# A change to a kernel

A Trainium2 kernel in raw Bass. Each change is traced through the code before it is run; then its result is given, and at the end why.

## The inputs

From the reference program:

~~~python
D_MODEL = 1024
BATCH = 1
SEQ = 1024
DEPTH = 2
N_META = 16
HEAD_DIM = 64
RWKV_HEADS = 8
RWKV_WIDTH = RWKV_HEADS * HEAD_DIM
DECAY_LORA = 64
ICLR_LORA = 64
GATE_LORA = 160
GN_EPS = 64e-5
MLA_HEADS = 8
QK_NOPE_DIM = 64
QK_ROPE_DIM = 32
V_HEAD_DIM = 64
Q_LORA_RANK = 256
KV_LORA_RANK = 256
ROPE_THETA = 10000.0
ATTN_BLOCK = 128
MLA_WIDTH = MLA_HEADS * V_HEAD_DIM
D_FF = 2816
CONV_WIDTH = 3
N_BRANCHES = 2
RWKV_COLS = 3 * RWKV_WIDTH + DECAY_LORA + ICLR_LORA + GATE_LORA
MLA_COLS = Q_LORA_RANK + KV_LORA_RANK + QK_ROPE_DIM
GATE_COLS = N_BRANCHES * D_MODEL
IN_COLS = RWKV_COLS + MLA_COLS + GATE_COLS
DEEPNORM_ALPHA = float((2 * DEPTH) ** 0.25)
DEEPNORM_BETA = float((8 * DEPTH) ** -0.25)
LN_EPS = 1e-5
RMS_EPS = 1e-6
kernel_name = "hybrid_rwkv7_mla_convffn_deepnorm"
~~~

The reference program's inputs, by name, type and shape:

~~~text
x: float32 [1, 1024, 1024]
meta_tokens: float32 [16, 1024]
ln_in_g: float32 [1024]
ln_in_b: float32 [1024]
w_in: float32 [2, 1024, 4416]
mu_shift: float32 [2, 1824]
w0: float32 [2, 512]
w_lora_up: float32 [2, 64, 512]
a0: float32 [2, 512]
a_lora_up: float32 [2, 64, 512]
g_lora_up: float32 [2, 160, 512]
k_k: float32 [2, 512]
k_a: float32 [2, 512]
r_k: float32 [2, 8, 64]
lnx_g: float32 [2, 512]
lnx_b: float32 [2, 512]
q_norm_g: float32 [2, 256]
w_uq: float32 [2, 256, 768]
kv_norm_g: float32 [2, 256]
w_uk: float32 [2, 256, 512]
w_uv: float32 [2, 256, 512]
w_proj_rwkv: float32 [2, 512, 1024]
w_proj_mla: float32 [2, 512, 1024]
w_out: float32 [2, 1024, 1024]
ln1_g: float32 [2, 1024]
ln1_b: float32 [2, 1024]
w_up: float32 [2, 1024, 5632]
conv_w: float32 [2, 3, 5632]
conv_b: float32 [2, 5632]
w_down: float32 [2, 2816, 1024]
ln2_g: float32 [2, 1024]
ln2_b: float32 [2, 1024]
~~~

## The kernel

This version passes the check below. Parts that the changes do not touch are left out, as marked.

~~~python
import itertools
import math
from contextlib import ExitStack
import concourse.bass as bass
from concourse import mybir
F32 = mybir.dt.float32
F32R = mybir.dt.float32r
ACT = mybir.ActivationFunctionType
ALU = mybir.AluOpType
AX = mybir.AxisListType
P = 128
DM = 1024
# ... lines 13 to 15 left out
DEPTH = 2
KD = DM // P
NB = 3
NW = 348
TP = NB * NW
# ... lines 21 to 39 left out
FT = FF // P
# ... lines 41 to 47 left out
ALPHA = float((2 * DEPTH) ** 0.25)
# ... lines 49 to 57 left out
    def __init__(self, sem, credit=0, step=1):
        self.sem, self.credit, self.step = sem, credit, step
    def of(self, n):
        return n * self.step + self.credit * self.step
# ... lines 62 to 65 left out
        self.sem, self.names, self.per, self.at = sem, list(names), len(names), 0
# ... lines 67 to 69 left out
    def did(self, ins, name):
        assert self.names[self.at] == name, (self.names[self.at], name)
        self.at = (self.at + 1) % self.per
        ins.then_inc(self.sem, 1)
    def of(self, i, name, back=0):
        value = i * self.per + (1 - back) * self.per + self.names.index(name) + 1
        assert not isinstance(value, int) or value > 0, (i, name, back)
        return value
# ... lines 78 to 86 left out
        self.block = self.block_cm.__enter__()
# ... lines 88 to 94 left out
def build(nc, a, out):
    ds = bass.ds
    cursor = [0]
    def place(name, shape, dt, at):
        n = 4
        for s in shape[1:]:
            n *= s
        t = nc.alloc_sbuf_tensor_at(name, shape, dt, offset=at)
        cursor[0] = at + (n + 31) // 32 * 32
        return t
    def after(name, shape, dt=F32):
        return place(name, shape, dt, cursor[0])
    cursor[0] = 16512
    h_hi = after("h_hi", [P, KD, TP], F32R)
    low_tiles_at = cursor[0]
    h_lo = after("h_lo", [P, KD, TP], F32R)
    w_at = cursor[0]
    w_raw = [after(f"w_raw{i}", [P, 1024]) for i in range(2)]
    w_hi = [after(f"w_hi{i}", [P, 1024], F32R) for i in range(2)]
    w_lo = [after(f"w_lo{i}", [P, 1024], F32R) for i in range(2)]
# ... lines 115 to 121 left out
    consts = after("consts", [P, 5])
# ... lines 123 to 126 left out
    pset = [psum[:, 0:NB, 0:NW], psum[:, NB:2 * NB, 0:NW]]
# ... lines 128 to 147 left out
    def product(bank, kt, lhs_hi, lhs_lo, rhs_hi, rhs_lo, ready=None):
        last = None
        for k in range(kt):
            if ready is not None:
                ready(k)
            passes = ((lhs_hi, rhs_hi), (lhs_hi, rhs_lo), (lhs_lo, rhs_hi))
            for q, (w, x) in enumerate(passes):
                for n in range(NB):
                    last = nc.tensor.matmul(bank[:, n, :], w(k), x(k)[:, nrange(n)],
                                            start=(k == 0 and q == 0),
                                            stop=(k == kt - 1 and q == 2))
        return last
# ... lines 160 to 173 left out
        for _ in range(n):
# ... lines 175 to 182 left out
    def load_unit(sp, u, s, loaded, split, parts):
        sp.wait_ge(split.sem, split.of(u - 1))
        for view, src in parts:
            sp.dma_start(view(w_raw[s]), src).then_inc(loaded[s].sem, 16)
    def split_unit(pool, u, s, loads, loaded, hi_done, split, free, width=1024):
        pool.wait_ge(loaded[s].sem, loaded[s].of(loads))
        pool.wait_ge(*free)
        nc.gpsimd.tensor_tensor(w_hi[s][:, 0:width], w_raw[s][:, 0:width], consts[:, 4:5].broadcast_to([P, width]), ALU.mult).then_inc(hi_done.sem, 1)
        pool.wait_ge(hi_done.sem, hi_done.of(u + 1))
        nc.gpsimd.tensor_tensor(w_lo[s][:, 0:width], w_raw[s][:, 0:width], w_hi[s][:, 0:width],
                                ALU.subtract).then_inc(split.sem, 1)
    def split_next(pool, u, hi_done, lo_done, width=1024):
        nc.gpsimd.tensor_tensor(w_hi[u][:, 0:width], w_raw[u][:, 0:width], consts[:, 4:5].broadcast_to([P, width]), ALU.mult).then_inc(hi_done, 1)
        pool.wait_ge(hi_done, u + 1)
        nc.gpsimd.tensor_tensor(w_lo[u][:, 0:width], w_raw[u][:, 0:width], w_hi[u][:, 0:width], ALU.subtract).then_inc(lo_done, 1)
        pool.wait_ge(lo_done, u + 1)
    def stream(s5):
        loaded0, loaded1, hi_done, split, used = s5
        return ((Count(loaded0, 0, 16), Count(loaded1, 0, 16)), Count(hi_done), Count(split, 2), Count(used, 2))
    def kview(kt, w=P):
        return lambda raw: raw[:, 0:kt * w].rearrange("p (k n) -> p k n", k=kt)
    def wtile(slot, kt, w=P, off=0):
        return lambda k: slot[:, k * w + off:k * w + off + P]
# ... lines 206 to 208 left out
    def hk(t):
        return lambda k: t[:, k, :]
# ... lines 211 to 218 left out
    cursor[0] = base + 4 * (TP + 1) + 12
# ... lines 220 to 255 left out
    with Phase(nc, "const_loaded", "inv_loaded", "act_steps", "dve_steps", "pool_steps", "pe_tr", "pe_rows", "rows_loaded", "first0_in", "first1_in", "ident_in", "first_up", "diag_zero", "diag_in",
# ... lines 257 to 264 left out
        def _(sp):
# ... lines 266 to 268 left out
            for i in range(1, NC):
                sp.dma_start(tok[:, i, :], a["x"][0, i * CH - META:(i + 1) * CH - META, :]).then_inc(tok_loaded[i], 16)
                if i == 5:
                    for u in range(2):
                        sp.dma_start(kview(KD)(w_raw[u]), first_unit(0, u)).then_inc(first_in[u], 16)
            sp.wait_ge(dves.sem, dves.of(0, f"zero{DEPTH - 1}"))
            for n in range(DEPTH):
# ... lines 276 to 291 left out
                sp.dma_start(kview(KD)(w_raw[n]), first_unit(0, 2 + n)).then_inc(first_in[n], 16)
# ... lines 293 to 342 left out
        def _(act):
# ... lines 344 to 363 left out
            for g, chunks in enumerate(in_groups):
                c0, n = chunks[0], len(chunks)
                for k in range(KD):
# ... lines 367 to 370 left out
                    acts.did(nc.scalar.activation(hst[m % 4][:, 0:n * CH], psum[:, 6 + k % 2 if g else k, 0:n * CH], ACT.Identity,
                                                  bias=inv[:, KD + k:KD + k + 1], scale=inv[:, k:k + 1]), f"aff{g}_{k}")
# ... lines 373 to 402 left out
        def _(pe):
# ... lines 404 to 417 left out
            def first(n, k):
                pe.wait_ge(pools.sem, pools.of(0, f"lo{n}_{k}"))
                for u in range(2):
                    w_h, w_l_ = wtile(w_hi[u], KD)(k), wtile(w_lo[u], KD)(k)
# ... lines 422 to 468 left out
    def layer(l):
        w_in_v = a["w_in"][l].rearrange("(k p) n -> p k n", p=P)
        vecs = vecs_of[l]
        cursor[0] = base
# ... lines 473 to 496 left out
        cursor[0] = pair_at
# ... lines 498 to 503 left out
        with Phase(nc, "raw0_loaded", "raw1_loaded", "hi_done", "split", "used", "act_steps", "dve_steps", "pe_tile",
# ... lines 505 to 507 left out
            hi_done, split, used = sm[2:5]
# ... lines 509 to 515 left out
            def _(sp):
# ... lines 517 to 521 left out
                sp.dma_start(corner[full, rest], a["c_causal"][0:1, CH - n:CH].broadcast_to([CH, n])).then_inc(corner_in, 16)
# ... lines 523 to 575 left out
            def _(pool):
                for n in range(2):
                    nc.gpsimd.tensor_tensor(w_hi[n][:, :], w_raw[1 - n][:, :], consts[:, 4:5].broadcast_to([P, 1024]), ALU.mult).then_inc(hi_done, 1)
                    pool.wait_ge(hi_done, n + 1)
                    nc.gpsimd.tensor_tensor(w_lo[n][:, :], w_raw[1 - n][:, :], w_hi[n][:, :], ALU.subtract).then_inc(split, 1)
            @block.tensor
            def _(pe):
                def tile(u, t):
                    if u >= 3:
                        pe.wait_ge(split, u - 2)
                    product(pset[t % 2], KD, wtile(w_hi3[u % 3], KD), wtile(w_lo3[u % 3], KD), hk(h_hi), hk(h_lo)).then_inc(used, 1)
# ... lines 587 to 628 left out
            def _(act):
# ... lines 630 to 634 left out
                def rms(t, n, name, bias):
                    act.wait_ge(pe_tile, n)
                    if n == 2:
                        act.wait_ge(dves.sem, dves.of(0, "n1"))
# ... lines 639 to 697 left out
        cursor[0] = rwkv_base
# ... lines 699 to 728 left out
        pe_n, act_n, dve_n = ["S0_0", "S0_1"], ["exp0_0", "exp0_1"], []
# ... lines 730 to 746 left out
        with Phase(nc, "pe_steps", "act_steps", "dve_steps", "qk00_in", "qk01_in", "qk10_in", "qk11_in", "v00_in", "v01_in", "v10_in", "v11_in", "y0_stored", "pads",
# ... lines 748 to 760 left out
            def _(sp):
# ... lines 762 to 780 left out
                for u in range(2):
                    sp.dma_start(kview(KD)(w_raw[u]), w_in_v[:, :, 3 * RW + u * P:3 * RW + (u + 1) * P]).then_inc(next_in, 16)
# ... lines 783 to 947 left out
        cursor[0] = rwkv_base
# ... lines 949 to 954 left out
        cursor[0] = rwkv_base
# ... lines 956 to 971 left out
        with Phase(nc, "raw0_loaded", "raw1_loaded", "hi_done", "split", "used", "act_pre", "dve_pre",
                   "act_steps", "dve_steps", "out0", "next_in",
                   "lora_in", "first0_in", "first1_in", "first_hi", "first_lo", "lora_up") as (block, sm):
            loaded, hi_done, split, used = stream(sm[0:5])
# ... lines 976 to 982 left out
            def _(sp):
                split.give(sp)
                sp.sem_inc(split.sem, 2)
# ... lines 986 to 995 left out
                for s in range(2):
                    sp.wait_ge(split.sem, split.of(nt + s + 1))
                    sp.dma_start(kview(KD)(w_raw[s]), w_in_v[:, :, GATE0 + s * P:GATE0 + (s + 1) * P]).then_inc(first_in[s], 16)
# ... lines 999 to 1001 left out
            def _(pool):
                used.give(pool)
                pool.sem_inc(hi_done.sem, 2)
                with pool.Fori(0, nt // 2) as i:
                    for s in range(2):
                        split_unit(pool, i * 2 + (2 + s), s, i + 1, loaded, hi_done, split, (used.sem, used.of(i * 2 + (1 + s))))
# ... lines 1008 to 1011 left out
            def _(pe):
                def tile(u, s):
                    pe.wait_ge(split.sem, split.of(u + 1))
                    product(pset[s], KD, wtile(w_hi[s], KD), wtile(w_lo[s], KD), hk(h_hi), hk(h_lo)).then_inc(used.sem, 1)
# ... lines 1016 to 1076 left out
        cursor[0] = gate_end
        gst = [after(f"gst{i}", [P, TP]) for i in range(2)]
        rest_at = cursor[0]
        cursor[0] = rwkv_base
# ... lines 1081 to 1085 left out
        cursor[0] = rest_at
# ... lines 1087 to 1106 left out
        pe_n, act_n, dve_n = [], ["sq0"], []
# ... lines 1108 to 1123 left out
        with Phase(nc, "raw0_loaded", "raw1_loaded", "pe_steps", "act_steps", "dve_steps",
# ... lines 1125 to 1135 left out
            def _(sp):
                def weights(u):
                    if u >= 3:
                        sp.wait_ge(dves.sem, dves.of(0, f"lo{u - 2}"))
                    sp.dma_start(kview(KD)(w_raw[u % 2]), w_in_v[:, :, GATE0 + u * P:GATE0 + (u + 1) * P]).then_inc(raw_in[u % 2].sem, 16)
# ... lines 1141 to 1407 left out
        cursor[0] = rwkv_base
        cursor[0] = chunks_end
# ... lines 1410 to 1414 left out
        cursor[0] = w_at
# ... lines 1416 to 1428 left out
        pe_n, act_n, dve_n = [], [], []
# ... lines 1430 to 1439 left out
        with Phase(nc, "pe_steps", "act_steps", "dve_steps", "chunk0_in", "chunk1_in", "chunk2_in", "inv0_in", "inv1_in", "zeros") as (block, sm):
# ... lines 1441 to 1615 left out
            def _(dve):
# ... lines 1617 to 1653 left out
                def spread(c, m, dst):
                    src = xc[c % 2][:, m, :, :].unsqueeze(2).broadcast_to([CH, HEADS, NBL, SB])
                    dves.did(tt(dst[c % 2][:, :, :].rearrange("p h (b s) -> p h b s", b=NBL), src,
                                diag.rearrange("p (b s) -> p b s", b=NBL).unsqueeze(1).broadcast_to([CH, HEADS, NBL, SB]), ALU.mult), f"{('xe', 'xte')[m]}{c}")
                def state_update(c):
# ... lines 1659 to 1663 left out
                    for e in range(2):
                        rows, cols = slice(e * HD, (e + 1) * HD), slice(e * HD, (e + 1) * HD)
                        mine(f"h{c}a{e}")
                        dves.did(tt(st_bd[rows, :, cols], st_bd[rows, :, cols], decay[rows, :, c:c + 1].broadcast_to([HD, RT, HD]), ALU.mult), f"h{c}b{e}")
# ... lines 1668 to 1697 left out
        TOP = 229344 - 4 * KD * TP
        cursor[0] = rwkv_base + (4 * RT * TP + 31) // 32 * 32
# ... lines 1700 to 1705 left out
        y_hi = place("y_hi", [P, RT, TP], F32R, TOP)
        y_lo = place("y_lo", [P, RT, TP], F32R, TOP + 4 * RT * TP)
        grs = place("grs", [P, RT, TP], F32, TOP + 4 * RT * TP)
        grows = slice(ROPE, ROPE + G1)
        z = place("z", [P, KD, TP], F32, base)
        m_lo = place("m_lo", [P, KD, TP], F32R, base)
# ... lines 1712 to 1714 left out
        low_at = cursor[0]
        assert gn_end <= low_at
        gbuf = [after(f"gbuf{i}", [P, TP]) for i in range(2)]
        mt = after("mt", [P, TP])
        assert cursor[0] <= TOP, (cursor[0], TOP)
        m_hi = place("m_hi", [P, KD, TP], F32R, TOP)
        acc = place("acc", [P, KD, TP], F32, mid_at)
# ... lines 1722 to 1731 stand in the diff
        lsq_end = cursor[0]
        PAIR = 4 * TD
        dw_bytes = 4 * KF * P
        def pieces(name, n, at):
            his = place(f"{name}_hi", [P, n, TD], F32R, at)
            los = place(f"{name}_lo", [P, n, TD], F32R, at + n * PAIR)
            raws = place(f"{name}_raw", [P, n, TD], F32, at + n * PAIR)
            return [(his[:, i, :], los[:, i, :], raws[:, i, :]) for i in range(n)], raws
        def down_slot(name, at):
            return (place(f"{name}_hi", [P, KF * P], F32R, at), place(f"{name}_lo", [P, KF * P], F32R, at + dw_bytes),
                    place(f"{name}_raw", [P, KF * P], F32, at + dw_bytes))
        wsum = [place(f"wsum{i}", [P, 4, MF * P], F32, base + 8192 * i) for i in range(2)]
        ring_a, raws_a = pieces("ring_a", 5, base)
        slot_c = down_slot("slot_c", base + 10 * PAIR)
        assert base + 10 * PAIR + 2 * dw_bytes <= mid_at
        ring_b, raws_b = pieces("ring_b", 1, low_pair_at)
        assert low_pair_at + 2 * PAIR <= TOP
        xq = place("xq", [P, KF, TD], F32, 16512)
        zq = place("zq", [P, KF, TD], F32, 16512 + KF * PAIR)
        ring_c, raws_c = pieces("ring_c", 5, 16512 + 2 * KF * PAIR)
        assert 16512 + 2 * KF * PAIR + 10 * PAIR <= w_at
# ... lines 1753 to 1759 stand in the diff
        assert w_at + 4 * dw_bytes <= w_end
        def ring_slot(x, k):
            return ring[(x * KF + k) % RING]
        lsq = [cv["g", 0], cv["v", 0]]
        ot = [[place(f"ot{h}{i}", [P, 512], F32, base + 2048 * (8 * h + i)) for i in range(SEQ // P)] for h in range(2)]
        cursor[0] = lsq_end
        assert cursor[0] <= 229344, cursor[0]
        assert KD == 8
        low_tiles = place("low_tiles", [P, KD, TP], F32, low_tiles_at)
        low_view = [low_tiles[:, k, :] for k in range(KD)]
        cursor[0] = lsq_end
# ... lines 1771 to 1791 left out
        def shifted_pe(pe, n):
            for c in range(NB):
                last = nc.tensor.matmul(n.mean_bank[:, c, :], ones[:, :], acc[:, KD - 1, nrange(c)], start=False, stop=True)
# ... lines 1795 to 1804 left out
        def shifted_act(act, n):
            for b in range(NB):
                act.wait_ge(n.pe.sem, n.pe.of(0, f"C{b}"))
                n.act.did(nc.scalar.activation(c_mean[:, nrange(b)], psum[:, 6 + b % 2, 0:NW], ACT.Copy, scale=1.0 / (SHIFT * P)), f"cc{b}")
            for k in range(KD):
# ... lines 1810 to 1819 left out
                n.act.did(nc.scalar.activation(dst[:, :], d_last[:, :] if k == KD - 1 else acc[:, k, :], ACT.Square), f"sq{k}")
# ... lines 1821 to 1882 left out
        def out_pe(pe, n, turned):
            def turn(k, i):
                return nc.tensor.transpose(psum[:, i, k % 4 * P:(k % 4 + 1) * P], acc[:, k, META + i * P:META + (i + 1) * P], ident[:, :])
# ... lines 1886 to 1927 left out
        def norm_pe(pe, n):
            for c in range(NB):
                last = nc.tensor.matmul(n.mean_bank[:, c, :], ones[:, :], acc[:, KD - 1, nrange(c)], start=False, stop=True)
# ... lines 1931 to 1938 left out
        def norm_act(act, n):
            for k in range(KD):
# ... lines 1941 to 1943 left out
                n.act.did(nc.scalar.activation(lsq[k % 2][:, :], acc[:, k, :], ACT.Square), f"sq{k}")
            act.wait_ge(n.pe.sem, n.pe.of(0, f"v{KD - 1}"))
            n.act.did(nc.scalar.activation(chunks3(lrs[:, :]), n.var_bank, ACT.Ln, bias=EPS_LN, scale=1.0 / DM), "ln")
            act.wait_ge(n.act.sem, n.act.of(0, "ln"))
            n.act.did(nc.scalar.activation(lrs[:, :], lrs[:, :], ACT.Exp, scale=-0.5), "rs")
            for k in range(0 if n.final else KD):
                act.wait_ge(n.dve.sem, n.dve.of(0, f"n{k}"))
                n.act.did(nc.scalar.activation(h_hi[:, k, :], acc[:, k, :], ACT.Identity, bias=vecs[:, n.b_col + k:n.b_col + k + 1]), f"hi{k}")
        def norm_dve(dve, n, other=None):
            stt = nc.vector.scalar_tensor_tensor
            dve.wait_ge(n.pe.sem, n.pe.of(0, "mean"))
            for k in range(KD):
                n.dve.did(stt(chunks3(acc[:, k, :]), n.mean_bank, -1.0 / DM, chunks3(acc[:, k, :]), ALU.mult, ALU.add), f"c{k}")
# ... lines 1957 to 1961 left out
            def scaled(k):
                n.dve.did(stt(acc[:, k, :], acc[:, k, :], vecs[:, n.g_col + k:n.g_col + k + 1], lrs[:, :], ALU.mult, ALU.mult), f"n{k}")
            scaled(0)
            for k in range(KD):
# ... lines 1966 to 1968 left out
                n.dve.did(stt(h_lo[:, k, :], acc[:, k, :], vecs[:, n.b_col + k:n.b_col + k + 1], h_hi[:, k, :], ALU.add, ALU.subtract), f"lo{k}")
        pe_n = [f"{x_}{p}" for p in range(FT) for x_ in "gv"]
# ... lines 1971 to 1987 left out
        def down_bank(u):
            return (6, 0, 2, 4)[u % 4]
        with Phase(nc, "m_raw0_loaded", "m_raw1_loaded", "m_hi_done", "m_split", "m_used", "o_steps", "n1_pe", "n1_act", "n1_dve",
                   "raw0_loaded", "raw1_loaded", "hi_done", "split", "used", "pe_steps", "act_steps", "dve_steps", "pads", "tot_zero",
# ... lines 1992 to 1998 stand in the diff
            loaded, hi_done, split, used = stream(sm[9:14])
            pes, acts, dves = Steps(sm[14], pe_n), Steps(sm[15], act_n), Steps(sm[16], dve_n)
            pads, tot_zero = sm[17:19]
            n2 = Norm(sm[19:22], [f"t{m}" for m in range(1, KD - 1)], [], V_L2G, V_L2B, pset[0], pset[1], l + 1 == DEPTH)
# ... lines 2003 to 2016 left out
            m0s, m1s = Steps(sm[38], ["x", "z0", "z1"]), Steps(sm[39], ["m0", "z0", "lo0", "m1", "z1", "lo1"])
            m_rounded, next_up, first_sum, turned, stored = sm[40:45]
            HALF = KD // 2
            w_rw_v = a["w_proj_rwkv"][l].rearrange("(k p) n -> p k n", p=P)
# ... lines 2021 to 2026 stand in the diff
            CUTS = ((0, 5), (5, KF))
# ... lines 2028 to 2033 stand in the diff
            def down_source(i, j):
                if i in SUM_OF:
                    return wsum_d[SUM_AT[SUM_OF[i]], j]
                kb, mb = BLOCK_AT[i]
# ... lines 2038 to 2046 left out
            def _(sp):
# ... lines 2048 to 2052 left out
                def unit(u, s, kt, src):
                    load_unit(sp, u, s, m_loaded, m_split, [(kview(kt), src)])
# ... lines 2055 to 2062 left out
                with sp.Fori(0, HALF - 1) as i:
# ... lines 2064 to 2071 left out
                for s in range(2):
                    gate_row(0, s, 1, (m0s.sem, m0s.of(HALF - 1, f"z{s}")))
                with sp.Fori(0, HALF - 1) as i:
                    for s in range(2):
                        unit(i * 2 + (KD + 2 + s), s, RT, w_ml_v[:, :, ds(i * (2 * P) + (2 + s) * P, P)])
                        gate_row(i + 1, s, 1, (m1s.sem, m1s.of(i, f"m{s}")))
                with sp.Fori(0, HALF) as i:
# ... lines 2079 to 2088 stand in the diff
                        sp.wait_ge(m_used.sem, m_used.of(3 * KD))
                    else:
                        sp.wait_ge(wsum_out[b], 16 * (k // 2))
                    for q, (kb, mb) in enumerate(((0, 1), (0, 0), (1, 1), (1, 0))):
                        sp.dma_start(wsum[b][:, q, :], w_dn[(kb * KF + k) * P:(kb * KF + k + 1) * P, mb * MF * P:(mb + 1) * MF * P]).then_inc(wsum_in[b], 16)
# ... lines 2094 to 2101 left out
                    sp.wait_ge(dves.sem, dves.of(0, f"f{p}"))
                    sp.dma_start(f_d[p], cv["v", p % 2][:, 0:T]).then_inc(f_out[p % 2], 16)
                def down_unit(u):
                    x, i, j = down_units[u]
# ... lines 2106 to 2112 stand in the diff
                    else:
# ... lines 2114 to 2120 stand in the diff
                for p in range(FT):
                    if p >= 2:
                        up_unit(2 * p)
                        up_unit(2 * p + 1)
# ... lines 2125 to 2160 left out
                if l + 1 < DEPTH:
                    sp.wait_ge(pdn.sem, pdn.of(0, done_name(2, 1)))
                    for s in range(2):
                        sp.dma_start(kview(KD)(w_raw[s]), first_unit(l + 1, s)).then_inc(next_in[s], 16)
                    for s in range(2):
                        sp.wait_ge(next_lo, s + 1)
                        sp.dma_start(kview(KD)(w_raw[s]), first_unit(l + 1, 2 + s)).then_inc(next_in[s], 16)
# ... lines 2168 to 2180 left out
            def _(pool):
                def weight_sums(k):
# ... lines 2183 to 2187 left out
                    sums.did(nc.gpsimd.tensor_tensor(a21, a11, a21, ALU.subtract), f"s3_{k}")
                    pool.wait_ge(sums.sem, sums.of(0, f"s3_{k}"))
                    sums.did(nc.gpsimd.tensor_tensor(a11, a22, a11, ALU.subtract), f"s2_{k}")
                    pool.wait_ge(sums.sem, sums.of(0, f"s2_{k}"))
                    sums.did(nc.gpsimd.tensor_tensor(a12, a12, a11, ALU.subtract), f"s4_{k}")
                m_used.give(pool)
                for s in range(2):
                    split_unit(pool, s, s, 1, m_loaded, m_hi_done, m_split, (m_used.sem, m_used.of(s - 1)), RT * P)
                with pool.Fori(0, KD - 1) as i:
                    for s in range(2):
                        split_unit(pool, i * 2 + (2 + s), s, i + 2, m_loaded, m_hi_done, m_split, (m_used.sem, m_used.of(i * 2 + (1 + s))), RT * P)
                with pool.Fori(0, HALF) as i:
                    for s in range(2):
# ... lines 2201 to 2211 stand in the diff
                    hi, lo, raw = slots[u % 3]
                    pool.wait_ge(slot_hi.sem, slot_hi.of(0, f"w{u}"))
                    slot_lo.did(nc.gpsimd.tensor_tensor(lo[:, :], raw[:, :], hi[:, :], ALU.subtract), f"w{u}")
                if l + 1 < DEPTH:
                    for s in range(2):
                        pool.wait_ge(next_hi, s + 1)
                        nc.gpsimd.tensor_tensor(w_lo[s][:, :], w_raw[s][:, :], w_hi[s][:, :], ALU.subtract).then_inc(next_lo, 1)
                    pool.wait_ge(next_in[0], 16 * 2)
                    pool.wait_ge(pdn.sem, pdn.of(0, done_name(*down_units[-1][1:])))
                    nc.gpsimd.tensor_tensor(w_hi3[2][:, :], w_raw[0][:, :], consts[:, 4:5].broadcast_to([P, 1024]), ALU.mult).then_inc(next_hi, 1)
                    pool.wait_ge(next_hi, 3)
                    nc.gpsimd.tensor_tensor(w_lo3[2][:, :], w_raw[0][:, :], w_hi3[2][:, :], ALU.subtract).then_inc(next_lo, 1)
            @block.tensor
            def _(pe):
                def up_products(p):
                    if p == 0:
                        pe.wait_ge(split.sem, split.of(2))
                        two_products(w_hi, w_lo, high_ready, low_ready, lambda last, s: pes.did(last, f"{'gv'[s]}0"))
# ... lines 2230 to 2238 stand in the diff
                    b = down_bank(u)
                    pe.wait_ge(slot_lo.sem, slot_lo.of(0, f"w{u}"))
                    if u == 1:
                        pe.wait_ge(acts.sem, acts.of(0, f"cg{FT - 1}"))
# ... lines 2243 to 2246 left out
                    for k in range(KF):
# ... lines 2248 to 2250 left out
                        for q, (w, t) in enumerate(((w_h, hi), (w_h, lo), (w_l_, hi))):
# ... lines 2252 to 2260 left out
                def high_ready(k):
                    pe.wait_ge(n1.act.sem, n1.act.of(0, f"hi{k}"))
                def low_ready(k):
                    pe.wait_ge(n1.dve.sem, n1.dve.of(0, f"lo{k}"))
# ... lines 2265 to 2296 left out
                def merged(u, s, kt, x_hi_, x_lo_, free, ready=None):
                    pe.wait_ge(m_split.sem, m_split.of(u + 1))
                    pe.wait_ge(*free)
                    product(pset[1 - s], kt, wtile(w_hi[s], kt), wtile(w_lo[s], kt), hk(x_hi_), hk(x_lo_), ready).then_inc(m_used.sem, 1)
                def y_ready(k):
                    pe.wait_ge(gd.sem, gd.of(0, f"lo{k}"))
                def m_ready(k):
                    pe.wait_ge(m1s.sem, m1s.of(k // 2, f"lo{k % 2}"))
# ... lines 2305 to 2312 left out
                for s in range(2):
                    merged(KD + s, s, RT, x_hi, x_lo, (m0s.sem, m0s.of(HALF - 1, f"z{s}")), x_ready if s == 0 else None)
                with pe.Fori(0, HALF - 1) as i:
                    for s in range(2):
                        merged(i * 2 + (KD + 2 + s), s, RT, x_hi, x_lo, (m1s.sem, m1s.of(i, f"m{s}")))
                for s in range(2):
                    merged(2 * KD + s, s, KD, m_hi, m_lo, (m1s.sem, m1s.of(HALF - 1, f"m{s}")), m_ready if s == 0 else None)
                n1.pe.give(pe)
                def shift_inside(k):
# ... lines 2322 to 2325 left out
                    if k == 3:
                        pe.wait_ge(n1.act.sem, n1.act.of(0, "cc0"))
                        shift_pe(pe, n1, 2)
                for i in range(HALF - 2):
                    for s in range(2):
                        merged(i * 2 + (2 * KD + 2 + s), s, KD, m_hi, m_lo, (outs.sem, outs.of(i, f"r{s}")), shift_inside if i * 2 + 2 + s == SHIFT + 1 else None)
                def mean_inside(k):
                    if k == KD - 3:
                        pe.wait_ge(outs.sem, outs.of(HALF - 1, "t0"))
                        mean_of_first(n1)
                for s in range(2):
                    merged(3 * KD - 2 + s, s, KD, m_hi, m_lo, (outs.sem, outs.of(HALF - 2, f"r{s}")), mean_inside if s else None)
                pe.wait_ge(outs.sem, outs.of(HALF - 1, "r1"))
                shifted_pe(pe, n1)
# ... lines 2340 to 2348 left out
                if l + 1 < DEPTH:
                    pe.wait_ge(next_lo, 2)
                    two_products(w_hi, w_lo, lambda k: pe.wait_ge(n2.act.sem, n2.act.of(0, f"hi{k}")), lambda k: pe.wait_ge(n2.dve.sem, n2.dve.of(0, f"lo{k}")), lambda last, s: last.then_inc(next_up, 1))
# ... lines 2352 to 2355 left out
            def _(act):
# ... lines 2357 to 2363 left out
                def log(j):
                    act.wait_ge(gp.sem, gp.of(0, f"S{j}"))
                    ga.did(nc.scalar.activation(chunks3(grs[:, j, :]), pset[0], ACT.Ln, bias=EPS_GN, scale=1.0 / HD), f"ln{j}")
# ... lines 2367 to 2374 left out
                for j in range(RT):
                    act.wait_ge(ga.sem, ga.of(0, f"ln{j}"))
                    ga.did(nc.scalar.activation(grs[:, j, :], grs[:, j, :], ACT.Exp, scale=-0.5), f"rs{j}")
# ... lines 2378 to 2381 left out
                with act.Fori(0, HALF) as i:
                    act.wait_ge(x_in, i * 16 + 16)
                    nc.scalar.activation(x_hi[:, ds(i, 1), :].rearrange("p o t -> p (o t)"), mt[:, :], ACT.Copy).then_inc(x_rounded, 1)
                with act.Fori(0, HALF) as i:
                    for s in range(2):
                        act.wait_ge(m1s.sem, m1s.of(i, f"z{s}"))
                        nc.scalar.activation(m_hi[:, ds(i * 2 + s, 1), :].rearrange("p o t -> p (o t)"), mt[:, :], ACT.Copy).then_inc(m_rounded, 1)
                n1.act.give(act)
# ... lines 2390 to 2398 stand in the diff
                    col, tile = "gv".index(x_), p % 2
                    act.wait_ge(pes.sem, pes.of(0, f"{x_}{p}"))
                    if p >= 2:
                        act.wait_ge(dves.sem, dves.of(0, f"f{p - 2}"))
                    acts.did(nc.scalar.activation(up[x_, tile][:, 2:TP + 2].rearrange("p (b n) -> p b n", b=NB), pset[col], ACT.Copy), f"r{x_}{p}")
                    if p >= 2 and x_ == "v":
                        act.wait_ge(f_out[tile], 16 * (p // 2))
                    at = V_CW + col * FT + p
                    acts.did(nc.scalar.activation(chunks3(cv[x_, tile][:, :]), pset[col], ACT.Identity,
                                                  scale=vecs[:, at + 4 * FT:at + 4 * FT + 1], bias=vecs[:, at + 6 * FT:at + 6 * FT + 1]), f"c{x_}{p}")
# ... lines 2409 to 2429 left out
                for p in range(FT):
                    taken(p, "g")
                    if p == FT - 1:
                        slot_high(0)
                        for k in range(6):
                            piece_high(0, k)
# ... lines 2436 to 2441 stand in the diff
                    piece_high(0, k)
                slot_high(2)
                for u, (x, i, j) in enumerate(down_units):
                    if x + 1 < len(ORDER):
# ... lines 2446 to 2453 left out
                for s in range(2 if l + 1 < DEPTH else 0):
                    act.wait_ge(next_in[s], 16)
                    act.wait_ge(pdn.sem, pdn.of(0, done_name(2, 2)))
                    nc.scalar.activation(w_hi[s][:, :], w_raw[s][:, :], ACT.Copy).then_inc(next_hi, 1)
# ... lines 2458 to 2462 left out
            def _(dve):
# ... lines 2464 to 2474 left out
                def low(j):
                    dve.wait_ge(ga.sem, ga.of(0, f"hi{j}"))
                    gd.did(nc.vector.tensor_tensor(y_lo[:, j, :], gt[j % 2][:, :], y_hi[:, j, :], ALU.subtract), f"lo{j}")
# ... lines 2478 to 2496 left out
                m1s.give(dve)
                one = lambda ap: ap.rearrange("p o t -> p (o t)")
                with dve.Fori(0, HALF) as i:
                    dve.wait_ge(x_rounded, i + 1)
                    m0s.did(nc.vector.tensor_tensor(one(x_lo[:, ds(i, 1), :]), mt[:, :], one(x_hi[:, ds(i, 1), :]), ALU.subtract), "x")
                    for s in range(2):
                        dve.wait_ge(m_used.sem, m_used.of(i * 2 + (s + 1)))
                        dve.wait_ge(gate_in[s], i * 16 + 16)
                        m0s.did(nc.vector.tensor_tensor(chunks3(one(z[:, ds(i * 2 + s, 1), :])), pset[1 - s], chunks3(gbuf[s][:, :]), ALU.mult), f"z{s}")
                with dve.Fori(0, HALF) as i:
                    for s in range(2):
                        t = ds(i * 2 + s, 1)
                        dve.wait_ge(m_used.sem, m_used.of(i * 2 + (KD + s + 1)))
                        dve.wait_ge(gate_in[s], i * 16 + 16 * (HALF + 1))
                        dve.wait_ge(m1s.sem, m1s.of(i, "lo0") if s else m1s.of(i, "lo1", 1))
                        m1s.did(nc.vector.tensor_tensor(chunks3(mt[:, :]), pset[1 - s], chunks3(gbuf[s][:, :]), ALU.mult), f"m{s}")
                        dve.wait_ge(m1s.sem, m1s.of(i, f"m{s}"))
                        m1s.did(nc.vector.tensor_tensor(mt[:, :], mt[:, :], one(z[:, t, :]), ALU.add), f"z{s}")
                        dve.wait_ge(m_rounded, i * 2 + (s + 1))
                        m1s.did(nc.vector.tensor_tensor(one(m_lo[:, t, :]), mt[:, :], one(m_hi[:, t, :]), ALU.subtract), f"lo{s}")
                nc.vector.memset(tot[:, :], 0.0).then_inc(tot_zero, 1)
                outs.give(dve)
                n1.dve.give(dve)
                nc.vector.tensor_tensor(acc[:, 0, :], h_hi[:, 0, :], h_lo[:, 0, :], ALU.add).then_inc(first_sum, 1)
                dve.wait_ge(first_sum, 1)
                dve.wait_ge(tot_zero, 1)
                for k in range(KD):
                    i, s = k // 2, k % 2
                    dve.wait_ge(m_used.sem, m_used.of(2 * KD + k + 1))
                    if k:
                        dve.wait_ge(outs.sem, outs.of(i, "p0") if s else outs.of(i - 1, "p1"))
                    outs.did(stt(chunks3(acc[:, k, :]), chunks3(acc[:, k, :]), ALPHA, pset[1 - s], ALU.mult, ALU.add), f"r{s}")
                    if k == KD - 1:
                        break
                    outs.did(nc.vector.tensor_tensor(acc[:, k + 1, :], h_hi[:, k + 1, :], h_lo[:, k + 1, :], ALU.add), f"p{s}")
# ... lines 2532 to 2534 left out
                    if k == SHIFT:
                        dve.wait_ge(n1.pe.sem, n1.pe.of(0, f"C{NB - 1}"))
                    outs.did(nc.vector.tensor_tensor(tot[:, :], tot[:, :], acc[:, k, :], ALU.add), f"t{s}")
                    for j in DEVIATED.get(k, ()):
                        dve.wait_ge(outs.sem, outs.of(i, f"t{s}"))
                        deviate(dve, n1, j)
                    for j in SUMMED.get(k, ()):
                        square_sum(dve, n1, j)
                dve.wait_ge(outs.sem, outs.of(HALF - 1, "r1"))
                shifted_dve(dve, n1)
# ... lines 2545 to 2551 stand in the diff
                    dves.did(stt(c[:, :], t[:, 1:TP + 1], vecs[:, at + 2 * FT:at + 2 * FT + 1], c[:, :], ALU.mult, ALU.add), f"t1{x_}{p}")
                    dve.wait_ge(dves.sem, dves.of(0, f"t1{x_}{p}"))
                    dves.did(stt(c[:, :], t[:, 0:TP], vecs[:, at:at + 1], c[:, :], ALU.mult, ALU.add), f"t0{x_}{p}")
                def product_of(p):
# ... lines 2556 to 2559 left out
                def piece_low(x, k):
# ... lines 2561 to 2563 left out
                    p_lo.did(nc.vector.tensor_tensor(lo, piece_source(i, x, k), hi, ALU.subtract), f"{i}_{k}")
                def piece_sum(i, k):
# ... lines 2566 to 2575 left out
                    p_sum.did(nc.vector.tensor_tensor(dst[:, k, :], src[:, k, :], dst[:, k, :], ALU.subtract), f"{i}_{k}")
                def down_taken(u):
# ... lines 2578 to 2582 left out
                    for q, (first, c) in enumerate(TARGETS[i]):
                        t = acc[:, j + MF * first, c * TD:(c + 1) * TD].rearrange("p (b n) -> p b n", b=2)
                        ddn.did(nc.vector.tensor_tensor(t, t, psum[:, b:b + 2, 0:TQ], ALU.add), f"d{i}_{j}_{q}")
                def summed(m):
                    if m > 1:
                        dve.wait_ge(n2.dve.sem, n2.dve.of(0, f"t{m - 1}"))
                    n2.dve.did(nc.vector.tensor_tensor(tot[:, :], acc[:, 0, :] if m == 1 else tot[:, :], acc[:, m, :], ALU.add), f"t{m}")
# ... lines 2590 to 2595 left out
                        conv(p, "v")
                        product_of(p)
                for k in range(6, KF):
                    piece_low(0, k)
# ... lines 2600 to 2605 stand in the diff
                    if x + 1 < len(ORDER):
                        nxt = ORDER[x + 1]
                        if nxt in (5, 6, 7, 4) and j in (1, 2):
                            for k in (range(6) if j == 1 else range(6, KF)):
                                piece_sum(nxt, k)
# ... lines 2611 to 2674 left out
~~~

## The check

Each version is built for the chip and then run in the instruction-level simulator with its race detector on. The run must end, and the outputs must be finite and agree with the reference within bounds. A version can fail by a data race, a semaphore race, a deadlock, NaN or inf, wrong values, a read of memory that it has not written, or a refusal by the build. The simulator fills memory that was never written with NaN and refuses most reads of bytes that still belong to an earlier tile.

## Change 1, to the kernel above

~~~diff
--- before.py
+++ after.py
@@ -1722,10 +1722,13 @@
         cursor[0] = low_at
         tot = after("tot", [P, TP])
         lrs = tot
+        ab = after("ab", [P, KD])
         cv_last = after("cv_last", [P, TP])
-        ab = after("ab", [P, KD])
-        assert cursor[0] <= TOP, (cursor[0], TOP)
         low_pair_at = cursor[0]
+        early_hi = place("early_hi", [P, 1024], F32R, low_at + (4 * TP + 31) // 32 * 32 + 32)
+        early_lo = place("early_lo", [P, 1024], F32R, low_pair_at)
+        early_raw = place("early_raw", [P, 1024], F32, low_pair_at)
+        assert low_at + (4 * TP + 31) // 32 * 32 + 32 + 4096 <= low_pair_at and low_pair_at + 4096 <= TOP
         cursor[0] = TOP
         up = {(x_, i): after(f"up_{x_}{i}", [P, TP + 2]) for i in range(2) for x_ in "gv"}
         cv = {(x_, i): cv_last if (x_, i) == ("v", 1) else after(f"cv_{x_}{i}", [P, TP]) for i in range(2) for x_ in "gv"}
@@ -1753,7 +1756,7 @@
         yq = place("yq", [P, KF, TD], F32, TOP)
         ring_d, _ = pieces("ring_d", 2, TOP + KF * PAIR)
         assert TOP + KF * PAIR + 4 * PAIR <= 229344
-        ring_e, _ = pieces("ring_e", 1, low_at + (4 * TP + 31) // 32 * 32)
+        ring_e, _ = pieces("ring_e", 1, low_at + (4 * TP + 31) // 32 * 32 + 32)
         ring = ring_a + ring_b + ring_c + ring_d + ring_e
         assert len(ring) == RING
         slots = [slot_c, down_slot("slot_a", w_at), down_slot("slot_b", w_at + 2 * dw_bytes)]
@@ -1992,7 +1995,7 @@
                    "n2_pe", "n2_act", "n2_dve", "next0_in", "next1_in", "next_hi", "next_lo", "ab_done", "pe_down", "dve_down",
                    "g_pe", "g_act", "g_dve", "w_g_in", "bonus_in", "gate0_in", "gate1_in", "x_in", "x_rounded", "m0_steps", "m1_steps", "m_rounded", "next_up", "first_sum", "turned", "stored",
                    "f0_out", "f1_out", "wsum0_in", "wsum1_in", "wsum0_out", "wsum1_out", "wsum_steps", "slot0_in", "slot1_in", "slot2_in", "slot_hi", "slot_lo",
-                   "piece_hi", "piece_sum", "piece_lo", "ring0_in", "ring1_in", "ring2_in", "ring3_in", "xa_in", "xb_in", "ya_in", "yb_in", "za_in", "zb_in") as (block, sm):
+                   "piece_hi", "piece_sum", "piece_lo", "ring0_in", "ring1_in", "ring2_in", "ring3_in", "xa_in", "xb_in", "ya_in", "yb_in", "za_in", "zb_in", "early_in", "early_split") as (block, sm):
             m_loaded, m_hi_done, m_split, m_used = stream(sm[0:5])
             outs = Steps(sm[5], ["r0", "p0", "t0", "r1", "p1", "t1"])
             n1 = ShiftedNorm(sm[6:9], [f"acc{k}" for k in range(KD)], V_L1G, V_L1B, pset[1], pset[0])
@@ -2021,6 +2024,8 @@
             w_ml_v = a["w_proj_mla"][l].rearrange("(k p) n -> p k n", p=P)
             w_out_v = a["w_out"][l].rearrange("(k p) n -> p k n", p=P)
             w_up_v = a["w_up"][l].rearrange("(k p) n -> p k n", p=P)
+            early_in, early_split = sm[70:72]
+            EARLY = 2
             w_dn = a["w_down"][l]
             w_dn_v = w_dn.rearrange("(k p) n -> p k n", p=P)
             UNITS = 2 * FT
@@ -2028,6 +2033,10 @@
             BLOCK_AT = {1: (0, 1), 2: (1, 1), 4: (1, 0)}
             SUM_AT = {1: 3, 2: 0, 3: 1, 4: 2}
             SUM_OF = {5: 1, 6: 2, 7: 3, 3: 4}
+            def turn(u):
+                return u - (u > EARLY)
+            def unit_at(r):
+                return r + (r >= EARLY)
             def up_source(u):
                 col = (u % 2) * FF + (u // 2) * P
                 return w_up_v[:, :, col:col + P]
@@ -2079,10 +2088,12 @@
                     for s in range(2):
                         unit(i * 2 + (2 * KD + s), s, KD, w_out_v[:, :, ds(i * (2 * P) + s * P, P)])
                 split.give(sp)
+                sp.wait_ge(m1s.sem, m1s.of(HALF - 1, "lo1"))
+                sp.dma_start(kview(KD)(early_raw), up_source(EARLY)).then_inc(early_in, 16)
                 def up_unit(u):
                     if u < 2:
                         sp.wait_ge(m_split.sem, m_split.of(3 * KD - 1 + u))
-                    load_unit(sp, u, u % 2, loaded, split, [(kview(KD), up_source(u))])
+                    load_unit(sp, max(turn(u), 3) if u >= 2 else u, u % 2, loaded, split, [(kview(KD), up_source(u))])
                 def wsum_load(k):
                     b = k % 2
                     if k < 2:
@@ -2106,7 +2117,7 @@
                     if u == 0:
                         wsums_stored()
                     elif u == 1:
-                        sp.wait_ge(split.sem, split.of(UNITS))
+                        sp.wait_ge(split.sem, split.of(UNITS - 1))
                         sp.wait_ge(pes.sem, pes.of(0, f"g{FT - 1}"))
                     elif u == 2:
                         sp.wait_ge(pes.sem, pes.of(0, f"v{FT - 1}"))
@@ -2114,7 +2125,7 @@
                         sp.wait_ge(pdn.sem, pdn.of(0, done_name(*down_units[u - 3][1:])))
                     raw = slots[u % 3][2][:, :].rearrange("p (k n) -> p k n", n=P)
                     sp.dma_start(raw, down_source(i, j)).then_inc(slot_in[u % 3], 16)
-                for u in range(4):
+                for u in (0, 1, 3):
                     up_unit(u)
                 wsum_load(0)
                 wsum_load(1)
@@ -2201,11 +2212,16 @@
                         split_unit(pool, i * 2 + (2 * KD + s), s, i + (KD + 1), m_loaded, m_hi_done, m_split, (m_used.sem, m_used.of(i * 2 + (2 * KD - 1 + s))))
                 sums.give(pool)
                 slot_lo.give(pool)
-                for u in range(UNITS):
+                pool.wait_ge(early_in, 16)
+                nc.gpsimd.tensor_tensor(early_hi[:, :], early_raw[:, :], consts[:, 4:5].broadcast_to([P, 1024]), ALU.mult).then_inc(early_split, 1)
+                pool.wait_ge(early_split, 1)
+                nc.gpsimd.tensor_tensor(early_lo[:, :], early_raw[:, :], early_hi[:, :], ALU.subtract).then_inc(early_split, 1)
+                for r in range(UNITS - 1):
+                    u = unit_at(r)
                     if u == 1:
                         pool.wait_ge(n1.dve.sem, n1.dve.of(0, f"d{KD - 1}"))
-                    split_unit(pool, u, u % 2, u // 2 + 1, loaded, hi_done, split,
-                               (pes.sem, pes.of(0, pe_n[u - 2])) if u >= 2 else (m_used.sem, m_used.of(3 * KD - 1 + u)))
+                    split_unit(pool, r, u % 2, u // 2 + 1 - (u % 2 == 0 and u > EARLY), loaded, hi_done, split,
+                               (pes.sem, pes.of(0, pe_n[u - 2 if u != EARLY + 2 else u - 4])) if r >= 2 else (m_used.sem, m_used.of(3 * KD - 1 + u)))
                     if u % 2 and 1 <= u // 2 <= KF:
                         weight_sums(u // 2 - 1)
                 for u in range(NU):
@@ -2230,9 +2246,15 @@
                         keep_warm(6, 3)
                         return
                     for s, x_ in enumerate("gv"):
-                        pe.wait_ge(split.sem, split.of(2 * p + s + 1))
+                        u = 2 * p + s
+                        if u == EARLY:
+                            pe.wait_ge(early_split, 2)
+                            w_h, w_l_ = early_hi, early_lo
+                        else:
+                            pe.wait_ge(split.sem, split.of(turn(u) + 1))
+                            w_h, w_l_ = w_hi[u % 2], w_lo[u % 2]
                         pe.wait_ge(acts.sem, acts.of(0, f"c{x_}{p - 1}"))
-                        pes.did(product(pset[s], KD, wtile(w_hi[s], KD), wtile(w_lo[s], KD), hk(h_hi), hk(h_lo)), f"{x_}{p}")
+                        pes.did(product(pset[s], KD, wtile(w_h, KD), wtile(w_l_, KD), hk(h_hi), hk(h_lo)), f"{x_}{p}")
                 def down_product(u):
                     x, i, j = down_units[u]
                     w_h, w_l_, _ = slots[u % 3]
@@ -2390,9 +2412,10 @@
                 shifted_act(act, n1)
                 nc.scalar.activation(ab[:, :], vecs[:, V_L1B:V_L1B + KD], ACT.Copy, scale=ALPHA).then_inc(ab_done, 1)
                 act.wait_ge(ab_done, 1)
-                for k in range(KD):
-                    act.wait_ge(n1.dve.sem, n1.dve.of(0, f"lo{k}"))
-                    n1.act.did(nc.scalar.activation(acc[:, k, :], acc[:, k, :], ACT.Identity, bias=ab[:, k:k + 1], scale=ALPHA), f"acc{k}")
+                def carried():
+                    for k in range(KD):
+                        act.wait_ge(n1.dve.sem, n1.dve.of(0, f"lo{k}"))
+                        n1.act.did(nc.scalar.activation(acc[:, k, :], acc[:, k, :], ACT.Identity, bias=ab[:, k:k + 1], scale=ALPHA), f"acc{k}")
                 p_hi.give(act)
                 slot_hi.give(act)
                 def taken(p, x_):
@@ -2436,6 +2459,8 @@
                         gated(p)
                         slot_high(1)
                     taken(p, "v")
+                    if p == 0:
+                        carried()
                     if p < FT - 1:
                         gated(p)
                 for k in range(6, KF):
@@ -2545,7 +2570,6 @@
                 for x_, p_ in up:
                     nc.vector.memset(up[x_, p_][:, 0:2], 0.0).then_inc(pads, 1)
                 dve.wait_ge(pads, 4)
-                dve.wait_ge(n1.act.sem, n1.act.of(0, f"acc{KD - 1}"))
                 def conv(p, x_):
                     c, t, at = cv[x_, p % 2], up[x_, p % 2], V_CW + "gv".index(x_) * FT + p
                     dve.wait_ge(acts.sem, acts.of(0, f"c{x_}{p}"))
@@ -2600,6 +2624,7 @@
                 conv(FT - 1, "v")
                 product_of(FT - 1)
                 n2.dve.give(dve)
+                dve.wait_ge(n1.act.sem, n1.act.of(0, f"acc{KD - 1}"))
                 for u, (x, i, j) in enumerate(down_units):
                     if u:
                         down_taken(u - 1)
~~~

### Trace

1. Hunks in order.
 - Layout: `ab` goes ahead of `cv_last`. `early_hi` is placed over `cv_last`, and `early_lo`/`early_raw` at `low_pair_at`. One assert is replaced.
 - `ring_e` moves up 32 bytes.
 - Two semaphores, `early_in` and `early_split`, are `sm[70:72]`.
 - `EARLY = 2`, `turn` and `unit_at` renumber the up units.
 - SP: an early DMA, a new load count, the wait `split.of(UNITS - 1)`, and first loads (0, 1, 3).
 - Pool: the early split, then a loop over ranks r.
 - PE: g1 takes the early weights.
 - ACT: the `acc` rescale becomes `carried()`, called after `taken(0, "v")`.
 - DVE: the wait on `acc{KD-1}` moves from before the convolutions to before the down loop.

2. Bytes. TP = 3*348 = 1044, so a row is 4176 bytes, padded to 4192. From `low_at`: `tot` 0..4176, `ab` 4192..4224, `cv_last` 4224..8400, `low_pair_at` = 8416. The old order (`cv_last` 4192, `ab` 8384) also ended at 8416. `early_hi` is at 4192+32 = 4224 and takes 4096 bytes, ending at 8320, below 8416. `ring_b` already needs `low_pair_at + 2 * PAIR <= TOP`, and the new assert checks 4096. `ring_e` starts at 4224, above `ab`. The dropped `cursor[0] <= TOP` is implied by the new assert.

3. Old tenants of those bytes: `gbuf1` at 4192..8368 and `mt` at 8384..12560. Can the early DMA land on a live `mt`? SP first executes `sp.wait_ge(m1s.sem, m1s.of(HALF - 1, "lo1"))`. The last `lo1` is the last DVE read of `mt`, and it follows `dve.wait_ge(m_rounded, ...)`, the ACT read. `gbuf1` was last read by the `m1` step, which `lo1` follows through two waits. Pool writes `early_hi` only after `early_in` reaches 16, so it inherits this order. Its DMA fills were waited on through `gate_in`.

4. Does that new wait stall SP in a cycle? The preceding loads run up to merge unit 23, which needs unit 21 split, which needs unit 19 used. Unit 16 on PE already waits `m_ready` through every `lo`, so `lo1` has happened by then. No cycle.

5. Pool's early split. `early_hi` is written with increment 1; `pool.wait_ge(early_split, 1)` orders the cores; then `early_lo` overwrites `early_raw` in place, element for element, which is the layout `down_slot` uses too. All operands are SBUF, as GpSimd requires. `early_split` reaches 2, which PE awaits before g1, so the three operand sets are written before their first read.

6. Semaphore list: `m_raw0_loaded` is 0, `pads` 17, `ab_done` 26, `m0_steps` 38 (matching `sm[38]`), `next_up` 41, `stored` 44, `f0_out` 45, `slot0_in` 52, `piece_hi` 57, `ring0_in` 60, `zb_in` 69. The new names are 70 and 71. The slice is right.

7. Pool ranks with UNITS = 44: r = 0,1,2,3,4,...,42 gives u = 0,1,3,4,5,...,43. Load counts: u=0 needs 1; u=3 needs 2 on slot 1; u=4 needs 4//2+1-1 = 2 on slot 0; u=5 needs 3; u=42 needs 21, because slot 0 has 22 even units less one; u=43 needs 22. `hi_done.of(r + 1)` climbs by one per rank.

8. Free waits: u=3 waits `pe_n[1]` = v0, the last reader of slot 1. u=4 waits `pe_n[0]` = g0, since unit 2 never used slot 0. u=5 waits `pe_n[3]`; u=6 waits `pe_n[4]`; u=43 waits `pe_n[41]`. Correct.

9. Load waits, `split.of(arg - 1)`: u=3 has turn 2 lifted to 3, so it needs two splits, units 0 and 1; without the `max` unit 1's raw data could be overwritten. u=4: arg 3, two splits, unit 0 included. u=5: arg 4, three splits, unit 3 included. u=43: arg 42, 41 splits, ranks 0..40, so unit 41 included. The SP loop for p >= 2 loads 4..43, so unit 2 is fetched only once.

10. PE waits: p=0 uses `split.of(2)`; u=3 uses of(3), rank 2; u=4 uses of(4); u=43 uses of(43), the final total. Down unit 1 uses `split.of(UNITS - 1)` = 43, matching it; an unchanged 44 would have hung. Odd units all remain in the loop, so `weight_sums` still runs for each k.

11. When are early bytes reused? `cv["v", 1]` is `cv_last`; ACT writes it at `cv1` after `pes` v1. The Trainium skill's tensor-engine page states that matmuls start and complete in program order, so v1 implies g1 has read `early_hi` and `early_lo`. `ring_b`, piece index 5, overlays `early_lo`; its `piece_high(0, k)` runs at p = FT-1. The DMA that fills its raw part is in left-out lines, but its source for k=5 is an f tile of p >= 5, stored after v1.

12. The moved rescale. Formerly ACT waited for all `lo{k}` before `taken(0, "g")`. Could ACT now overwrite `up`/`cv` while DVE is still normalising? `taken` waits on pes g0, and g0 consumed `h_lo` under `low_ready(k)`, which waits `n1.dve` `lo{k}`. The order survives transitively. `carried` itself waits `lo{k}` per tile. `ab` at 4192..4224 has `tot` below and `cv_last` above, and nothing printed overwrites it before p=0.

13. Removed DVE wait. It ordered DVE accumulation into `acc` after ACT's scaling. The convolutions touch `up`, `cv` and `vecs`, not `acc`; `conv` waits its own `c` step. The wait reappears before the down loop, hence before the first `down_taken` and every `summed`. `n1.act` still fires `acc0..acc7` after its `hi` steps. ACT cannot wait in a loop: `carried` depends only on DVE's norm, which precedes `conv`.

14. Could the first normalisation use `cv_last` or the bytes at `low_pair_at` as scratch? `c_mean` and `d_last` are named in printed lines but bound in lines left out. `lsq` is `cv["g", 0]` and `cv["v", 0]`, at TOP, and `tot`/`lrs` end at 4176. None of these meets an early tile. For `c_mean` and `d_last` the deciding lines are left out.

15. Names: `turn` inside `out_pe` is local to it and does not disturb the new `turn(u)`. `EARLY`, `early_in` and `early_split` are bound in the phase before the engine blocks use them.

16. Weighing. No printed line gives a fault; the renumbering agrees at first, middle and last units, and the moved rescale keeps its orderings. The riskiest new access is `early_hi` written over `gbuf1`/`cv_last` while the merge tail and first norm run; the `lo1` wait closes the front and v1 before `cv1` closes the back. What remains is an unseen scratch alias, which would be a data race. The forecast is a pass.

Verdict before the run: it passes the check (chance of passing: 77 in 100).

### Result

The version passed the check. It also gave the right result on a Trainium2 chip.

## Why change 1 passed

A near version was refused by the build:

~~~text
AssertionError: SBUF tensor early_hi_10108 offset=186320 not aligned to 32
  line 2697, in kernel: build(nc, args, out)
  line 2654, in build: layer(l)
  line 1728, in layer: early_hi = place("early_hi", [P, 1024], F32R, low_at + 4 * TP + 64)
  line 102, in place: t = nc.alloc_sbuf_tensor_at(name, shape, dt, offset=at)
~~~

From that version to this one:

~~~diff
--- before.py
+++ after.py
@@ -1726,8 +1726,8 @@
         cv_last = after("cv_last", [P, TP])
         low_pair_at = cursor[0]
-        early_hi = place("early_hi", [P, 1024], F32R, low_at + 4 * TP + 64)
+        early_hi = place("early_hi", [P, 1024], F32R, low_at + (4 * TP + 31) // 32 * 32 + 32)
         early_lo = place("early_lo", [P, 1024], F32R, low_pair_at)
         early_raw = place("early_raw", [P, 1024], F32, low_pair_at)
-        assert low_at + 4 * TP + 64 + 4096 <= low_pair_at and low_pair_at + 4096 <= TOP
+        assert low_at + (4 * TP + 31) // 32 * 32 + 32 + 4096 <= low_pair_at and low_pair_at + 4096 <= TOP
         cursor[0] = TOP
         up = {(x_, i): after(f"up_{x_}{i}", [P, TP + 2]) for i in range(2) for x_ in "gv"}
~~~

The easiest place to break was the hand-placed start of `early_hi`. `place` rounds only the size by which it moves the cursor past `at`; the `at` it is given goes straight to `alloc_sbuf_tensor_at`.

The near version passed `low_at + 4 * TP + 64`. With TP = 1044 that is `low_at` + 4240, and 4240 = 132·32 + 16. The message gives offset 186320, so `low_at` was 182080, a multiple of 32, and the start was 16 bytes off. The build refused it: "not aligned to 32". That rule comes from the message, not from a skill page.

The passing line rounds the row first: `(4 * TP + 31) // 32 * 32 + 32` = 4192 + 32 = 4224 = 132·32. At the same `low_at` it starts at 186304, the padded end of `ab` (4192 to 4224) and the start of `cv_last`. `ring_e` takes the same expression, so it too clears `ab`.

The room was never the trouble. The near version's 4240 + 4096 = 8336 and this one's 8320 both fit below `low_pair_at` at 8416. The early low tile ends at 182080 + 8416 + 4096 = 194592, under TOP = 195936.

The trace in hindsight. The forecast was right. Step 2 decided it by computing 4224, but it tested only overlap and room; the 32-byte start that the near version missed was never asked about. Step 14 is false in saying `lsq` is "at TOP": four `up` tiles of 4192 padded bytes come first, so `cv["g", 0]` starts at TOP + 16768. Its conclusion stands. Step 11 rested on left-out lines for the source of piece 5, step 12 on the body of `two_products`, step 14 on the places of `c_mean` and `d_last`, and step 4 on the unprinted `give`. The simulator pass reports no race from these on its run; the chip result shows a right output there.

To carry over. When a tile is placed by a hand-written offset rather than through the cursor, reduce the start modulo 32 as well as checking its end: padding an unrounded row size by a multiple of 32 does not align it.
